# Four-layer conditioned transformer trunk: convolution mixers, window attention, differential attention

A Trainium2 kernel in Tile, and a series of changes to it. Each change is traced through the code, then its result is given.

The kernel runs four layers over 512 latent tokens and, in the first three, 256 context tokens, each layer a mixer (gated convolution, windowed attention or differential attention) followed by a convolutional feed-forward. Mixer and feed-forward weights stream from HBM through `get_w`, which splits each tile into a high and a low F32R half; `mm3` then accumulates three matmuls per product in PSUM. ScalarE and VectorE evacuate PSUM, split activations and apply softmax, norms and residuals, while GpSimd takes some elementwise work on SBUF. In `diff_attn`, Python generators (`prep`, `scores`, `values`, and the `finish` and `out_proj` fillers) are stepped in turn, so the position of each `yield` fixes the order in which instructions are emitted. Dependencies follow that emission order, and each tag's `bufs` sets how many of its tiles can be live at once.

## The kernel

This version passes the check below. Parts that the changes do not touch are left out, as marked.

~~~python
import math
from contextlib import ExitStack
import concourse.bass as bass
import concourse.tile as tile
from concourse import mybir
from concourse.masks import make_identity
F32 = mybir.dt.float32
F32R = mybir.dt.float32r
AF = mybir.ActivationFunctionType
ALU = mybir.AluOpType
AX = mybir.AxisListType
PSUM = bass.MemoryType.PSUM
P = 128
D = 1024
KC = D // P
SEQ = 512
CTX = 256
TOK = SEQ + CTX
D_FF = 2816
NF = D_FF // P
DEPTH = 4
HD = 64
EPS = 1e-6
LAM_INIT = 0.8 - 0.6 * math.exp(-0.3 * 2)
LAT = (0, SEQ, 0)
H0, H1 = (0, SEQ // 2, 0), (0, SEQ // 2, SEQ // 2)
CTXS = (1, CTX, 0)
REGIONS = (CTXS, LAT)
OFF = {0: 0, 1: SEQ}
def parts_of(regions):
    return [q for r in regions for q in ((H0, H1) if r is LAT else (r,))]
GRP = 2
class Trunk:
    def __init__(self, tc, A, out, stop=None):
        self.tc, self.nc, self.A, self.out, self.stop = tc, tc.nc, A, out, stop
        self.xside = "left"
    def plan_weights(self):
        A = self.A
        w = []
        for l in range(DEPTH):
            if l % 3 == 0:
                for g in range(KC // GRP + 1):
                    if g < KC // GRP:
                        for c in range(g * GRP, g * GRP + GRP):
                            for part in (1, 2, 0):
                                w.append(A[f"l{l}_sc_in"][part * KC + c])
                    if g > 0:
                        for c in range((g - 1) * GRP, g * GRP):
                            w.append(A[f"l{l}_sc_out"][c])
            elif l == 1:
                for grp in (2, 0, 1):
                    for kp in range(KC // 2):
                        w.append(A["l1_wa_qkv"][grp, kp])
                for c in range(KC):
                    w.append(A["l1_wa_out"][c])
            else:
                for grp in (4, 5, 2, 3, 0, 1):
                    for kp in range(KC // 2):
                        w.append(A["l2_da_qkv"][grp, kp])
                for c in range(KC):
                    w.append(A["l2_da_out"][c])
            for g in range(NF // GRP + 1):
                if g < NF // GRP:
                    for f in range(g * GRP, g * GRP + GRP):
                        w.append(A[f"l{l}_ffn_up"][NF + f])
                        w.append(A[f"l{l}_ffn_up"][f])
                if g > 0:
                    for f in range((g - 1) * GRP, g * GRP):
                        w.append(A[f"l{l}_ffn_down"][f])
        self.wplan = w
        self.wpos = 0
# ... lines 72 to 76 left out
    def _fetch(self):
        i = len(self.wraw)
        raw = self.wpool.tile([P, D], F32, name=f"wr{i}", tag="wr", bufs=self.WR)
        self.nc.sync.dma_start(raw, self.wplan[i])
        self.wraw.append(raw)
    def _split(self):
        i = len(self.wready)
        raw = self.wraw[i]
        hi = self.wpool.tile([P, D], F32R, name=f"wh{i}", tag="wh", bufs=self.WS)
        lo = self.wpool.tile([P, D], F32R, name=f"wl{i}", tag="wl", bufs=self.WS)
        self.nc.scalar.copy(hi, raw)
        self.nc.vector.tensor_tensor(lo, raw, hi.bitcast(F32), ALU.subtract)
        self.wready.append((hi, lo))
        self.wraw[i] = None
    def get_w(self, src):
        i = self.wpos
        while len(self.wraw) < min(len(self.wplan), i + self.LR):
            self._fetch()
        while len(self.wready) < min(len(self.wplan), i + self.LA + 1):
            self._split()
        assert self.wplan[i] is src or repr(self.wplan[i]) == repr(src)
        self.wpos += 1
        r = self.wready[i]
        self.wready[i] = None
        return r
    def ps(self, name):
        return self.pp.tile([P, 1024], F32, name=name, tag="ps", bufs=2)
    def pb(self, name):
        return self.pp.tile([P, 512], F32, name=name, tag="pb", bufs=4)
    def pt(self, name):
        return self.pp.tile([P, 512], F32, name=name, tag="pb", bufs=4)
    def small(self, n, name):
        return self.cp.tile([P, n], F32, name=name, tag=f"sm{n}", bufs=8)
    def ntmp(self, name, dt=F32):
        return self.cp.tile([P, SEQ], dt, name=name, tag="nt", bufs=4)
    def mm3(self, ps, wh, wl, xh, xl, first, last):
        mm = self.nc.tensor.matmul
        mm(ps, wh, xh, start=first, stop=False)
        mm(ps, wh, xl, start=False, stop=False)
        mm(ps, wl, xh, start=False, stop=last)
    def tr(self, out, x):
        self.nc.tensor.transpose(out.bitcast(F32R), x, self.identr)
    def rstd(self, v, src, n, width):
        nc = self.nc
        nc.vector.tensor_scalar(v, src, 1.0 / width, EPS, ALU.mult, ALU.add)
        r = self.small(n, "rstd")
        nc.gpsimd.tensor_tensor(r, v, self.mhalf[:, :n], ALU.pow)
        return r
    def bcast_cols(self, ps, r, n):
        for t in range(n):
            self.nc.tensor.matmul(ps[:, t * P:(t + 1) * P], r[:, t:t + 1].to_broadcast([P, P]), self.ident,
                                  start=True, stop=True)
    def setup(self, es):
        tc, nc, A = self.tc, self.nc, self.A
        self.cp = cp = es.enter_context(tc.tile_pool(name="const", bufs=1))
        self.pp = es.enter_context(tc.tile_pool(name="psum", bufs=1, space=PSUM))
        self.WR, self.WS = 3, 5
        self.wpool = es.enter_context(tc.tile_pool(name="w", bufs=1))
        pk = cp.tile([P, self.A["pack"].shape[1]], F32, name="pack")
        nc.sync.dma_start(pk, self.A["pack"])
        pos = 0
        def take(*dims):
            nonlocal pos
            n = math.prod(dims)
            v = pk[:, pos:pos + n]
            pos += n
            if len(dims) == 2:
                return v.rearrange("p (a b) -> p a b", b=dims[1])
            return v
        craw = take(KC, 2)
        self.cpair = cp.tile([P, KC, 2], F32, name="csilu")
        nc.scalar.activation(self.cpair, craw, AF.Silu)
        self.ident = cp.tile([P, P], F32, name="ident")
        make_identity(nc, self.ident)
        self.identr = cp.tile([P, P], F32R, name="identr")
        nc.vector.tensor_copy(self.identr, self.ident)
        self.ones = cp.tile([P, P], F32, name="ones")
        nc.gpsimd.memset(self.ones, 1.0)
        self.mhalf = cp.tile([P, 8], F32, name="mhalf")
        nc.gpsimd.memset(self.mhalf, -0.5)
        self.ada_b = [take(6, KC) for _ in range(DEPTH)]
        self.g1 = [take(KC) for _ in range(DEPTH)]
# ... lines 159 to 165 left out
        for l in range(DEPTH):
            for s in ((0, 1) if l < 3 else (0,)):
                self.mods[l, s] = cp.tile([P, 6, KC], F32, name=f"mod{l}_{s}")
        hL = [cp.tile([P, SEQ], F32, name=f"hL{k}") for k in range(KC)]
        self.hC2 = [cp.tile([P, 2, CTX], F32, name=f"hC{k}") for k in range(KC // 2)]
        hC = [self.hC2[k // 2][:, k % 2, :] for k in range(KC)]
        self.h = {0: hL, 1: hC}
    def load_h(self):
        for k in range(KC):
            self.nc.sync.dma_start(self.h[1][k], self.A["ctx"][k])
        for k in range(KC):
            self.nc.sync.dma_start(self.h[0][k], self.A["x"][k])
    def ada_vecs(self, l, m):
        return (0, 1) if l < 2 or (l == 2 and m < 2) else (0,)
    def ada_first(self, m):
        nc = self.nc
        acc = self.ps(f"adaf{m}")
        for k in range(KC):
            raw = self.wpool.tile([P, D], F32, name=f"adaf{m}_{k}", tag="wr", bufs=self.WR)
# ... lines 185 to 188 left out
        row = self.adap.tile([2, D], F32, name=f"adar{m}", tag="acc0", bufs=2)
# ... lines 190 to 197 left out
    def ada_mod(self, l, m):
        nc = self.nc
        vecs = self.ada_vecs(l, m)
        acc = {v: self.adap.tile([P, D], F32, name=f"acc{l}_{m}_{v}", tag=f"acc{v}", bufs=2 - v) for v in vecs}
        for k in range(KC):
            raw = self.wpool.tile([P, D], F32, name=f"adaw{l}_{m}_{k}", tag="wr", bufs=self.WR)
# ... lines 204 to 219 left out
    def ada_run(self, which):
        for l, m in which:
            yield from self.ada_mod(l, m)
    def tick(self, n):
        for _ in range(n):
            if next(self.ada, "end") == "end":
                break
    def norm_steps(self, l, s, second):
# ... lines 228 to 253 left out
        yield
        yield
        rb = pst[:, T:2 * T]
        self.bcast_cols(rb, r, nt)
        yield
        xs = []
        self.xn_next[s] = xs
        for k in range(KC):
            t1 = self.cp.tile([P, T], F32, name="nt1", tag="n1", bufs=3)
            nc.vector.scalar_tensor_tensor(t1, h[k], gsc[:, k:k + 1], rb, ALU.mult, ALU.mult)
            hi = xp.tile([P, T], F32R, name=f"xh{sid}_{off}_{k}", tag=f"xh{sid}", bufs=KC * (2 - sid))
            lo = xp.tile([P, T], F32R, name=f"xl{sid}_{off}_{k}", tag=f"xl{sid}", bufs=KC * (2 - sid))
            sh = mod[:, base, k:k + 1]
            nc.scalar.activation(hi, t1, AF.Identity, bias=sh)
            nc.vector.scalar_tensor_tensor(lo, t1, sh, hi.bitcast(F32), ALU.add, ALU.subtract)
            xs.append((hi, lo))
            if k % 2:
                yield
    def project(self, src, xn, regions, name):
        wh, wl = self.get_w(src)
        ps = self.ps(name)
        for s in parts_of(regions):
            sid, T, off = s
            o = ps[:, OFF[sid] + off:OFF[sid] + off + T]
            for k in range(KC):
                xh, xl = xn[s][k]
                w = slice(k * P, (k + 1) * P)
                self.mm3(o, wh[:, w], wl[:, w], xh, xl, k == 0, k == KC - 1)
        return ps
    def down_steps(self, units, ws, gate, parts, pools):
        nc = self.nc
        n = 0
        for part in parts:
            for oc in range(KC):
                for sid, T, off in part:
                    ps = pools[n % len(pools)]("pd")[:, :T]
                    n += 1
                    for i, u in enumerate(units):
                        xh, xl = [v[:, off:off + T] for v in u[sid]]
                        w = slice(oc * P, (oc + 1) * P)
                        self.mm3(ps, ws[i][0][:, w], ws[i][1][:, w], xh, xl, i == 0, i == len(units) - 1)
                    hk = self.h[sid][oc][:, off:off + T]
                    nc.vector.scalar_tensor_tensor(hk, ps, gate[sid][:, oc:oc + 1], hk, ALU.mult, ALU.add)
                    yield
    def down(self, units, rows, gate, streams, split=False):
        ws = [self.get_w(r) for r in rows]
        if split:
            self.boundary(units, ws, gate, parts_of(streams))
            return
        for _ in self.down_steps(units, ws, gate, [list(streams)], (self.pt, self.pb)):
            pass
    def begin(self, s):
        if self.next is None or s not in parts_of(self.next[1]):
            return iter(())
        if self.xn_next is None:
            self.close_x()
            self.open_x()
            self.xn_next = {}
        return self.norm_steps(self.next[0], s, self.next[2])
    def boundary(self, units, ws, gate, parts, before=()):
        prev = list(before)
        for s in parts:
            nrm = self.begin(s)
            for _ in self.down_steps(units, ws, gate, [[s]], (self.pt, self.pb)):
                next(nrm, None)
                for g in prev:
                    next(g, None)
            for g in prev:
                for _ in g:
                    pass
            prev = [nrm]
        for _ in prev[0]:
            pass
    def fill(self, n):
        while n and self.filler:
            if next(self.filler[0], self) is self:
                self.filler.pop(0)
            else:
                n -= 1
    def pads(self, y, streams):
        self.gp = []
        for i in range(2):
            g = y.tile([P, TOK + 4], F32, name=f"gp{i}")
            for col in (0, SEQ + 1, TOK + 2):
                self.nc.gpsimd.memset(g[:, col:col + 1], 0.0)
            self.gp.append(g)
    def taps(self, y, gp, w, b, n):
        nc = self.nc
        t = y.tile([P, TOK + 2], F32, name="cv", tag="cv", bufs=3)[:, :n]
        if b is None:
            nc.vector.tensor_scalar(t, gp[:, 1:1 + n], w[:, 1:2], 1.0, ALU.mult, ALU.mult)
        else:
            nc.vector.tensor_scalar(t, gp[:, 1:1 + n], w[:, 1:2], b, ALU.mult, ALU.add)
        nc.vector.scalar_tensor_tensor(t, gp[:, 0:n], w[:, 0:1], t, ALU.mult, ALU.add)
        nc.vector.scalar_tensor_tensor(t, gp[:, 2:2 + n], w[:, 2:3], t, ALU.mult, ALU.add)
        return t
    def unit(self, y, t, ps, streams):
        nc = self.nc
        W = sum(T for _, T, _ in streams)
        m = y.tile([P, TOK], F32, name="fm", tag="fm", bufs=2)
# ... lines 354 to 357 left out
        hi = y.tile([P, TOK], F32R, name="mh", tag="mh", bufs=2 * GRP)
        lo = y.tile([P, TOK], F32R, name="ml", tag="ml", bufs=2 * GRP)
        nc.scalar.copy(hi[:, :W], m[:, :W])
        nc.vector.tensor_tensor(lo[:, :W], m[:, :W], hi[:, :W].bitcast(F32), ALU.subtract)
        return {sid: (hi[:, OFF[sid]:OFF[sid] + T], lo[:, OFF[sid]:OFF[sid] + T]) for sid, T, _ in streams}
    def span(self, streams):
        return TOK + 1 if len(streams) == 2 else SEQ
    def pairs(self, n, up, rows, gate, streams, ticks):
        prev = None
        for g in range(n // GRP + 1):
            cur = None
            if g < n // GRP:
                fs = list(range(g * GRP, g * GRP + GRP))
                us = []
                for f in fs:
                    us.append(up(f))
                    if f < n - GRP:
                        self.tick(ticks)
                cur = (us, [rows[f] for f in fs])
            if prev is not None:
                self.down(*prev, gate, streams, split=(g == n // GRP))
            prev = cur
    def ffn(self, l, xn, streams, y, ticks=0):
        nc, A = self.nc, self.A
        n = self.span(streams)
        def up(f):
            gp = self.gp[f % 2]
            pg = self.project(A[f"l{l}_ffn_up"][NF + f], xn, streams, "pg")
            for sid, T, _ in streams:
                o = OFF[sid]
                nc.scalar.copy(gp[:, o + sid + 1:o + sid + 1 + T], pg[:, o:o + T])
            t = self.taps(y, gp, self.fcw[l][:, f, :], self.fcb[l][:, f:f + 1], n)
            nc.scalar.activation(t, t, AF.Silu)
            pa = self.project(A[f"l{l}_ffn_up"][f], xn, streams, "pa")
            return self.unit(y, t, pa, streams)
        gate = {sid: self.mods[l, sid][:, 5, :] for sid, _, _ in streams}
        self.pairs(NF, up, A[f"l{l}_ffn_down"], gate, streams, ticks)
    def conv_mixer(self, l, xn, streams, y, ticks=0):
        nc, A = self.nc, self.A
        n = self.span(streams)
        W = sum(T for _, T, _ in streams)
        win = A[f"l{l}_sc_in"]
        def up(c):
            gp = self.gp[c % 2]
            pc = self.project(win[KC + c], xn, streams, "pc")
            cs = y.tile([P, TOK], F32, name="cs", tag="fm", bufs=2)
            nc.scalar.copy(cs[:, :W], pc[:, :W])
            ph = self.project(win[2 * KC + c], xn, streams, "ph")
            for sid, T, _ in streams:
                o = OFF[sid]
                nc.vector.tensor_tensor(gp[:, o + sid + 1:o + sid + 1 + T], cs[:, o:o + T], ph[:, o:o + T], ALU.mult)
            t = self.taps(y, gp, self.scw[l][:, c, :], None, n)
            pb = self.project(win[c], xn, streams, "pb")
            return self.unit(y, t, pb, streams)
        gate = {sid: self.mods[l, sid][:, 2, :] for sid, _, _ in streams}
        self.pairs(KC, up, A[f"l{l}_sc_out"], gate, streams, ticks)
    def rope_tables(self, l, kind, yt):
        nc, A = self.nc, self.A
        cosf = yt.tile([P, SEQ // P, HD], F32, name=f"cos{l}", tag="pt", bufs=self.PT)
        nc.sync.dma_start(cosf, A["cos"])
        sinf = yt.tile([P, SEQ // P, HD], F32, name=f"sin{l}", tag="pt", bufs=self.PT)
        nc.sync.dma_start(sinf, A["sin"])
        gains = yt.tile([P, 2, 2, HD], F32, name=f"gain{l}")
        nc.sync.dma_start(gains, A[f"l{l}_gain"])
        tabs = {}
        for which, sc in (("q", HD ** -0.5), ("k", 1.0)):
# ... lines 424 to 426 left out
            gc = yt.tile([P, SEQ // P, HD], F32, name=f"gc{l}{which}")
            gs = yt.tile([P, SEQ // P, HD], F32, name=f"gs{l}{which}")
# ... lines 429 to 433 left out
    def qk_post(self, ps, n, tab, tt, out, y):
        nc = self.nc
        gain, gc, gs = tab
        sq = y.tile([P, 512], F32, name="pq", tag="pt", bufs=self.PT)[:, :n * HD]
# ... lines 438 to 441 left out
        t0 = y.tile([P, 512], F32, name="pt0", tag="pt", bufs=self.PT)[:, :n * HD]
# ... lines 443 to 449 left out
        u = y.tile([P, 512], F32, name="pu", tag="pt", bufs=self.PT)[:, :n * HD]
        nc.vector.tensor_tensor(u.rearrange("p (h d) -> p h d", d=HD), t0.rearrange("p (h d) -> p h d", d=HD),
                                gc[:, tt, None, :].to_broadcast(sh3), ALU.mult)
        w = y.tile([P, 512], F32, name="pw", tag="pt", bufs=self.PT)[:, :n * HD]
# ... lines 454 to 460 left out
    def tok_x(self, xn, tt):
        s, o = ((H0, H1, CTXS)[tt // 2], tt % 2 * P)
        return [(xh[:, o:o + P], xl[:, o:o + P]) for xh, xl in xn[s]]
# ... lines 464 to 477 left out
    def window_gqa(self, xn):
        nc, A = self.nc, self.A
        yc = self.tc.tile_pool(name="y1", bufs=1, side=self.yside)
        y = yc.__enter__()
        NT = TOK // P
        self.PT = 3
        ytc = self.tc.tile_pool(name="yt1", bufs=1, side=self.yside)
# ... lines 485 to 487 left out
        nsink = y.tile([P, 16], F32, name="nsink")
        nc.vector.tensor_scalar(nsink, sink, -1.0, None, ALU.mult)
        identr = self.identr
        kT1 = {0: y.tile([P, 4, SEQ], F32R, name="kT1L"), 1: y.tile([P, 4, CTX], F32R, name="kT1C")}
        kT2 = {0: y.tile([P, 2, SEQ], F32R, name="kT2L"), 1: y.tile([P, 2, CTX], F32R, name="kT2C")}
        vh = [y.tile([P, 256], F32R, name=f"vh{t}") for t in range(NT)]
        vl = [y.tile([P, 256], F32R, name=f"vl{t}") for t in range(NT)]
        qraw = [y.tile([P, D], F32, name=f"qraw{t}") for t in range(NT)]
        def rope_tt(tt):
            return tt if tt < SEQ // P else None
        def post_kv(tt, ps):
            nc.scalar.copy(vh[tt], ps[:, 256:512])
            nc.vector.tensor_tensor(vl[tt], ps[:, 256:512], vh[tt].bitcast(F32), ALU.subtract)
            kr = yt.tile([P, 512], F32, name="kr", tag="pt", bufs=self.PT)[:, :256]
            self.qk_post(ps[:, 0:256], 4, tabs["k"], rope_tt(tt), kr, yt)
            ks = yt.tile([P, 4, 2, HD], F32R, name="ks", tag="pt", bufs=self.PT)
            kl = yt.tile([P, 512], F32R, name="kl", tag="pt", bufs=self.PT)[:, :256]
# ... lines 505 to 518 left out
            def post_q(tt, ps, grp=grp):
                self.qk_post(ps, 8, tabs["q"], rope_tt(tt), qraw[tt][:, grp * 512:(grp + 1) * 512], yt)
# ... lines 521 to 523 left out
        mc = self.tc.tile_pool(name="mid", bufs=1, side=self.xside)
        mp = mc.__enter__()
        xb = self.open_x()
        maskf = xb.tile([P, 384], F32, name="maskf", tag="P", bufs=8)
# ... lines 528 to 532 left out
        mask = xb.tile([P, 384], F32R, name="mask")
        nc.vector.tensor_copy(mask, maskf)
        def pre(j, tt):
            half = j % 2
            qs = xb.tile([P, 4, 2, HD], F32R, name="qs", tag="qs", bufs=1)
            q3 = qraw[tt][:, j * 256:(j + 1) * 256].rearrange("p (h d) -> p h d", d=HD)
            nc.scalar.copy(qs[:, :, half, :], q3)
            nc.vector.tensor_tensor(qs[:, :, 1 - half, :], q3, qs[:, :, half, :].bitcast(F32), ALU.subtract)
            pt = self.pb("pqt")
            for i in range(4):
                self.tr(pt[:, i * P:(i + 1) * P], qs[:, i].rearrange("p a d -> p (a d)"))
            qT = xb.tile([P, 4, P], F32R, name="qT", tag="qT", bufs=2)
            nc.scalar.copy(qT, pt.rearrange("p (i t) -> p i t", i=4))
            return qT
        def keys_of(tt):
            if tt >= SEQ // P:
                return [4, 5], 0, 0
            b0, b1 = max(0, tt - 1), min(SEQ // P - 1, tt + 1)
            return list(range(b0, b1 + 1)) + [4, 5], b0, (b1 - b0 + 1) * P
        def scores(j, tt, qT, plist):
            hs = slice((j % 2) * HD, (j % 2) * HD + HD)
            keys, b0, nl = keys_of(tt)
            nk = nl + CTX
            lo0 = 512 - nl
            nm = self.small(4, "nm")
            sums = self.small(4, "sums")
            for i in range(4):
                s = self.ps("psS")
                if nl:
                    o = s[:, lo0:512]
                    m0 = (b0 - (tt - 1)) * P
                    nc.tensor.matmul(o, identr, mask[:, m0:m0 + nl], start=True, stop=False)
                    nc.tensor.matmul(o, qT[:, i, :], kT1[0][:, j, b0 * P:b0 * P + nl], start=False, stop=False)
                    nc.tensor.matmul(o, qT[hs, i, :], kT2[0][hs, j // 2, b0 * P:b0 * P + nl], start=False, stop=True)
                o = s[:, 512:768]
                nc.tensor.matmul(o, qT[:, i, :], kT1[1][:, j, :], start=True, stop=False)
                nc.tensor.matmul(o, qT[hs, i, :], kT2[1][hs, j // 2, :], start=False, stop=True)
                sv = s[:, lo0:lo0 + nk]
                hd = 4 * j + i
                nc.vector.tensor_reduce(nm[:, i:i + 1], sv, axis=AX.X, op=ALU.max, negate=True)
                nc.vector.tensor_tensor(nm[:, i:i + 1], nm[:, i:i + 1], nsink[:, hd:hd + 1], ALU.min)
                p = xb.tile([P, 640], F32, name="pP", tag="P", bufs=8)[:, :nk]
                nc.scalar.activation(p, sv, AF.Exp, bias=nm[:, i:i + 1], accum_out=sums[:, i:i + 1])
                plist.append(p)
                yield
            es = self.small(4, "es")
            nc.vector.tensor_tensor(es, nm, sink[:, 4 * j:4 * j + 4], ALU.add)
            nc.scalar.activation(es, es, AF.Exp)
            nc.vector.tensor_tensor(sums, sums, es, ALU.add)
            rs = self.small(4, "rs")
            nc.vector.reciprocal(rs, sums)
            for i in range(4):
                nc.gpsimd.tensor_scalar(plist[i], plist[i], rs[:, i:i + 1], 1.0, ALU.mult, ALU.mult)
        def values(j, tt, plist, mid):
            half = j % 2
            hs = slice(half * HD, half * HD + HD)
            keys, b0, nl = keys_of(tt)
            po = self.pb("pO")
            vs = slice((j // 2) * P, (j // 2) * P + P)
            for n, kt in enumerate(keys):
                pT = self.pt("pPT")
                for i in range(4):
                    nc.tensor.transpose(pT[:, i * P:(i + 1) * P], plist[i][:, n * P:(n + 1) * P], self.ident)
                th, tl = self.ntmp("pTh", F32R), self.ntmp("pTl", F32R)
                nc.scalar.copy(th, pT)
                nc.vector.tensor_tensor(tl, pT, th.bitcast(F32), ALU.subtract)
                self.mm3(po, vh[kt][:, vs], vl[kt][:, vs], th, tl, n == 0, n == len(keys) - 1)
                yield
            mh, ml = mid
            o = tt * P if nl else tt * P - SEQ
            pv = po[hs].rearrange("p (c t) -> p c t", c=4)
            nc.scalar.copy(mh[hs, :, o:o + P], pv)
            nc.vector.tensor_tensor(ml[hs, :, o:o + P], pv, mh[hs, :, o:o + P].bitcast(F32), ALU.subtract)
# ... lines 606 to 613 left out
        def start(u):
            pls[u] = []
            return scores(units[u][3], units[u][2], qTs.pop(u), pls[u])
        for _ in start(0):
            pass
        for u, (pr, s, tt, j, first, last) in enumerate(units):
            if first:
                mids[pr, s] = [mp.tile([P, 4, s[1]], F32R, name=f"m{x}{s[0]}", tag=f"m{x}{s[0]}", bufs=1 + s[0]) for x in "hl"]
# ... lines 622 to 625 left out
            while run:
                run = [g for g in run if next(g, self) is not self]
                n += 1
                if n == 2 and u + 2 < len(units):
                    qTs[u + 2] = pre(units[u + 2][3], units[u + 2][2])
                self.fill(1)
            if last:
                if s is CTXS:
                    ws[pr] = [self.get_w(A["l1_wa_out"][pr * 4 + c]) for c in range(4)]
                mh, ml = mids[pr, s]
                us = [{s[0]: (mh[:, c, :], ml[:, c, :])} for c in range(4)]
                if u + 1 < len(units):
                    self.filler.append(self.down_steps(us, ws[pr], gate, [[s]], (self.pb,)))
        self.fill(1000)
        self.close_x()
        yc.__exit__(None, None, None)
        self.xside = self.yside
        nrm = self.begin(CTXS)
        for _ in range(KC):
            next(nrm, None)
        self.boundary(us, ws[1], gate, (H0, H1), [nrm])
        mc.__exit__(None, None, None)
    def diff_attn(self, xn):
        nc, A = self.nc, self.A
        yc = self.tc.tile_pool(name="y2", bufs=1, side=self.yside)
        y = yc.__enter__()
        NT = TOK // P
        self.PT = 4
        ytc = self.tc.tile_pool(name="yt2", bufs=1, side=self.yside)
        dr = self.tc.tile_pool(name="vsp", bufs=1, space=bass.MemoryType.DRAM)
        vsp = dr.__enter__().tile([8, P, NT, P], F32, name="vspill")
        nlam = y.tile([P, 1], F32, name="nlam")
        kraw = [y.tile([P, D], F32, name=f"kraw{t}") for t in range(NT)]
        qraw = {}
        for t in range(4):
            qraw[0, t] = self.hC2[t].rearrange("p a t -> p (a t)")
            qraw[1, t] = y.tile([P, 512], F32, name=f"qraw1_{t}")
        yt = ytc.__enter__()
        tabs = self.rope_tables(2, "da", yt)
        lq = yt.tile([P, 4, HD], F32, name="lq", tag="pt", bufs=self.PT)
        nc.sync.dma_start(lq, A["l2_lam"])
        lp = yt.tile([P, 2, HD], F32, name="lp", tag="pt", bufs=self.PT)
# ... lines 668 to 670 left out
        nc.scalar.activation(ls, ls, AF.Exp)
        nc.vector.scalar_tensor_tensor(nlam, ls[:, 1:2], LAM_INIT, ls[:, 0:1], ALU.subtract, ALU.subtract)
        subg = self.subln
        nc.vector.tensor_scalar(subg, subg, 1.0 - LAM_INIT, None, ALU.mult)
        tts = list(range(NT))
        for grp in range(2):
            def post_v(tt, ps, grp=grp):
                vt = yt.tile([P, 4, P], F32, name="vt", tag="pt", bufs=self.PT)
                nc.scalar.copy(vt, ps.rearrange("p (h e) -> p h e", h=4))
                nc.sync.dma_start(vsp[grp * 4:grp * 4 + 4, :, tt, :].rearrange("h p e -> p h e"), vt)
            self.tok_project([A["l2_da_qkv"][4 + grp, kp] for kp in range(4)], xn, tts, post_v)
        for grp in range(2):
            def post_k(tt, ps, grp=grp):
                self.qk_post(ps, 8, tabs["k"], tt if tt < 4 else None, kraw[tt][:, grp * 512:(grp + 1) * 512], yt)
            self.tok_project([A["l2_da_qkv"][2 + grp, kp] for kp in range(4)], xn, tts, post_k)
        for grp in range(2):
            def post_q(tt, ps, grp=grp):
                self.qk_post(ps, 8, tabs["q"], tt, qraw[grp, tt], yt)
            self.tok_project([A["l2_da_qkv"][grp, kp] for kp in range(4)], xn, tts[:4], post_q)
        ytc.__exit__(None, None, None)
        self.close_x()
        mc = self.tc.tile_pool(name="mid", bufs=1, side=self.xside)
        mp = mc.__enter__()
        xb = self.open_x()
        def prep(hd, st):
            cs = slice(hd * P, (hd + 1) * P)
            vr = xb.tile([P, NT, P], F32, name="vr", tag="vr", bufs=1)
            nc.sync.dma_start(vr, vsp[hd])
            vh = xb.tile([P, NT, P], F32R, name="vh", tag="vhl", bufs=4)
            vl = xb.tile([P, NT, P], F32R, name="vl", tag="vhl", bufs=4)
            nc.scalar.copy(vh, vr)
            nc.gpsimd.tensor_tensor(vl, vr, vh.bitcast(F32), ALU.subtract)
            kT1 = [xb.tile([P, TOK], F32R, name=f"kT1_{c}", tag="kT1", bufs=4) for c in range(2)]
            kT2 = xb.tile([P, TOK], F32R, name="kT2", tag="kT2", bufs=2)
            st.update(vh=vh, vl=vl, kT1=kT1, kT2=kT2)
            yield
            for t0 in (0, 2, 4):
                ks = xb.tile([P, 2, 2, 2, HD], F32R, name="ks", tag="ks", bufs=2)
                kl = xb.tile([P, 2, P], F32R, name="kl", tag="kl", bufs=2)
                for a in range(2):
                    k3 = kraw[t0 + a][:, cs].rearrange("p (c d) -> p c d", c=2)
                    nc.scalar.copy(ks[:, a], k3[:, :, None, :].to_broadcast([P, 2, 2, HD]))
                    nc.vector.tensor_tensor(kl[:, a].rearrange("p (c d) -> p c d", c=2), k3, ks[:, a, :, 0, :].bitcast(F32), ALU.subtract)
                yield
                pt = self.pb("pkt")
                for a in range(2):
                    for c in range(2):
                        self.tr(pt[:, c * 256 + a * P:c * 256 + (a + 1) * P],
                                            ks[:, a, c].rearrange("p e d -> p (e d)"))
                for c in range(2):
                    nc.scalar.copy(kT1[c][:, t0 * P:(t0 + 2) * P], pt[:, c * 256:(c + 1) * 256])
                yield
                pt = self.pb("pkt2")
                for a in range(2):
                    self.tr(pt[:, a * P:(a + 1) * P], kl[:, a])
                nc.scalar.copy(kT2[:, t0 * P:(t0 + 2) * P], pt[:, :256])
                yield
        def qprep(hd, tt):
            st = xb.tile([P, 4, HD], F32R, name="qst", tag="qst", bufs=2)
            qc = (hd % 4) * P
            q3 = qraw[hd // 4, tt][:, qc:qc + P].rearrange("p (c d) -> p c d", c=2)
            nc.scalar.copy(st[:, 0:4:3, :], q3)
            nc.vector.tensor_tensor(st[:, 1:3, :], q3, st[:, 0:4:3, :].bitcast(F32), ALU.subtract)
            pt = self.pb("pqt")
            for c in range(2):
                self.tr(pt[:, c * P:(c + 1) * P], st[:, 2 * c:2 * c + 2].rearrange("p a d -> p (a d)"))
            qT = xb.tile([P, 2, P], F32R, name="qT", tag="qT", bufs=3)
            nc.scalar.copy(qT, pt[:, :256].rearrange("p (c t) -> p c t", c=2))
            return qT
        def scores(hd, qp, st, avs):
            kT1, kT2, s0 = st["kT1"], st["kT2"], st["s0"]
            for tt in (2 * qp, 2 * qp + 1):
                qT = qprep(hd, tt)
                yield
                s1 = self.small(1, "s1")
                sums = [s0[:, tt:tt + 1], s1]
                pts = []
                for c in range(2):
                    s = self.ps("psS")
                    hs = slice(c * HD, c * HD + HD)
                    for a, b in ((0, 512), (512, 768)):
                        nc.tensor.matmul(s[:, a:b], qT[:, c, :], kT1[c][:, a:b], start=True, stop=False)
                        nc.tensor.matmul(s[:, a:b], qT[hs, c, :], kT2[hs, a:b], start=False, stop=True)
                    nm = self.small(1, "nm")
                    nc.vector.tensor_reduce(nm, s[:, :TOK], axis=AX.X, op=ALU.max, negate=True)
                    p = xb.tile([P, TOK], F32, name="pP", tag="P", bufs=6)
                    nc.scalar.activation(p, s[:, :TOK], AF.Exp, bias=nm, accum_out=sums[c])
                    pts.append(p)
                    yield
                rs = self.small(1, "rs")
                nc.vector.reciprocal(rs, s1)
                nc.vector.scalar_tensor_tensor(rs, rs, nlam, s0[:, tt:tt + 1], ALU.mult, ALU.mult)
                nc.vector.scalar_tensor_tensor(pts[0], pts[1], rs, pts[0], ALU.mult, ALU.add)
                avs.append(pts[0])
        def values(qp, st, avs):
            vh, vl, oraw = st["vh"], st["vl"], st["oraw"]
            po = self.pb("pO")[:, :256]
            for n in range(0, NT, 2):
                pT = self.pt("pPT")
                for b in range(2):
                    for i in range(2):
                        nc.tensor.transpose(pT[:, b * 256 + i * P:b * 256 + (i + 1) * P],
                                            avs[i][:, (n + b) * P:(n + b + 1) * P], self.ident)
                th = xb.tile([P, 2, 256], F32R, name="aTh", tag="aT", bufs=4)
                tl = xb.tile([P, 2, 256], F32R, name="aTl", tag="aT", bufs=4)
                pv = pT.rearrange("p (b t) -> p b t", b=2)
                nc.scalar.copy(th, pv)
                nc.vector.tensor_tensor(tl, pv, th.bitcast(F32), ALU.subtract)
                for b in range(2):
                    t = n + b
                    self.mm3(po, vh[:, t, :], vl[:, t, :], th[:, b, :], tl[:, b, :], t == 0, t == NT - 1)
                yield
            nc.scalar.copy(oraw[:, qp * 256:(qp + 1) * 256], po)
        def finish(st, us):
            oraw, s0 = st["oraw"], st["s0"]
            sq = self.ntmp("osq")
            nc.scalar.activation(sq, oraw, AF.Square)
            yield
            pss = self.pb("oss")
            for t in range(4):
                nc.tensor.matmul(pss[:, t * P:(t + 1) * P], sq[:, t * P:(t + 1) * P], self.ones, start=True, stop=True)
            e = self.small(4, "oe")
            nc.vector.scalar_tensor_tensor(e, s0, EPS, s0, ALU.mult, ALU.mult)
            v = self.small(4, "ov")
            nc.vector.scalar_tensor_tensor(v, pss.rearrange("p (t q) -> p t q", q=P)[:, :, 0], 1.0 / P, e, ALU.mult, ALU.add)
            r = self.small(4, "rstd")
            nc.gpsimd.tensor_tensor(r, v, self.mhalf[:, :4], ALU.pow)
            yield
            yield
            pst = self.pb("ops")
            self.bcast_cols(pst, r, 4)
            on = self.ntmp("on")
            nc.vector.scalar_tensor_tensor(on, oraw, subg, pst, ALU.mult, ALU.mult)
            mh = mp.tile([P, SEQ], F32R, name="mh", tag="mh", bufs=3)
            ml = mp.tile([P, SEQ], F32R, name="ml", tag="ml", bufs=3)
            nc.scalar.copy(mh, on)
            nc.vector.tensor_tensor(ml, on, mh.bitcast(F32), ALU.subtract)
            us.append({0: (mh, ml)})
            yield
        gate = {0: self.mods[2, 0][:, 2, :]}
        states = [dict() for _ in range(8)]
        for _ in prep(0, states[0]):
            pass
        avs = {}
        def out_proj(us, hd):
            ws = [self.get_w(A["l2_da_out"][hd - 1 + i]) for i in range(2)]
            if hd < 7:
                yield from self.down_steps(us, ws, gate, [[LAT]], (self.pb,))
            else:
                self.last = (us, ws)
        def start(v):
            hd, qp = divmod(v, 2)
            st = states[hd]
            if qp == 0:
                st["s0"] = self.small(4, "s0")
                st["oraw"] = self.ntmp("oraw")
            avs[v] = []
            return scores(hd, qp, st, avs[v])
        us = []
        prepper = None
        for _ in start(0):
            pass
        for v in range(16):
            hd, qp = divmod(v, 2)
            run = [values(qp, states[hd], avs.pop(v))]
            if qp == 0 and hd < 7:
                prepper = prep(hd + 1, states[hd + 1])
            if qp == 1 and prepper is not None:
                for _ in prepper:
                    pass
                prepper = None
            if v + 1 < 16:
                run.insert(0, start(v + 1))
            while run:
                run = [g for g in run if next(g, self) is not self]
                if prepper is not None:
                    next(prepper, None)
                    next(prepper, None)
                self.fill(2)
            if qp == 1:
                self.filler.append(finish(states[hd], us))
                if hd % 2:
                    self.filler.append(out_proj(us, hd))
                    us = []
        self.fill(1000)
        dr.__exit__(None, None, None)
        self.close_x()
        yc.__exit__(None, None, None)
# ... lines 859 to 861 left out
    def run(self):
# ... lines 863 to 865 left out
        dp = es.enter_context(tc.tile_pool(name="arow", bufs=1, space=bass.MemoryType.DRAM))
        self.arow = dp.tile([12 * DEPTH, D], F32, name="adarows")
        self.plan_weights()
        adac = tc.tile_pool(name="ada", bufs=1, side=self.yside)
        self.adap = adac.__enter__()
        f1, f0 = self.ada_first(1), self.ada_first(0)
        next(f1)
        self.load_h()
        next(f0)
        next(f1)
        next(f0)
        self.ada = self.ada_run([(0, m) for m in (2, 4, 3)])
        phases = [(0, REGIONS, False), (0, REGIONS, True), (1, REGIONS, False), (1, REGIONS, True),
# ... lines 879 to 881 left out
        self.xn_next = None
        self.next = phases[0]
        for s in parts_of(REGIONS):
            for _ in self.begin(s):
                pass
        for i, (l, streams, second) in enumerate(phases):
            xn, self.xn_next = self.xn_next, None
            self.next = phases[i + 1] if i + 1 < len(phases) else None
            if l % 3 == 0 and not second:
                yc = tc.tile_pool(name=f"y{i}", bufs=1, side=self.yside)
                y = yc.__enter__()
                self.pads(y, streams)
                self.conv_mixer(l, xn, streams, y, ticks=5)
            elif not second:
                (self.window_gqa if l == 1 else self.diff_attn)(xn)
            else:
                if l % 3:
                    yc = tc.tile_pool(name=f"y{i}", bufs=1, side=self.yside)
# ... lines 900 to 903 left out
                if l in (1, 2):
                    adac = tc.tile_pool(name=f"ada{l}", bufs=1, side=self.yside)
                    self.adap = adac.__enter__()
                    self.ada = self.ada_run([(l + 1, m) for m in (1, 0, 2, 4, 3, 5)])
                self.ffn(l, xn, streams, y, ticks=4 if l == 0 else 3)
                self.tick(1000)
                if l == 0:
# ... lines 911 to 914 left out
                if l == 0:
                    adac.__exit__(None, None, None)
            if self.done(f"{'ffn' if second else 'mix'}{l}"):
                if l % 3 == 0 and not second:
                    yc.__exit__(None, None, None)
                    if l == 0:
# ... lines 921 to 929 left out
    def open_x(self):
        self.xc = self.tc.tile_pool(name="x", bufs=1, side=self.xside)
        self.xp = self.xc.__enter__()
        return self.xp
    def close_x(self):
        if self.xc is not None:
            self.xc.__exit__(None, None, None)
            self.xc = None
    @property
    def yside(self):
        return "right" if self.xside == "left" else "left"
    def done(self, name):
        return self.stop == name
def _layout(i):
# ... lines 944 to 946 left out
    C = np.ascontiguousarray
    def chan(v):
        return C(v.reshape(-1, P).T)
# ... lines 950 to 954 left out
        def cols(w):
            return C(w.reshape(KC, P, -1, P).transpose(2, 1, 0, 3).reshape(-1, P, D))
        def rows(w):
            return C(w.reshape(-1, P, D))
        def groups(w):
            return C(w.reshape(KC // 2, 2, P, -1, 512).transpose(3, 0, 2, 1, 4).reshape(-1, KC // 2, P, D))
# ... lines 961 to 972 left out
    def taps(w):
        return w.reshape(3, -1, P).transpose(2, 1, 0)
    def rep(v):
        return np.broadcast_to(v, (P,) + v.shape)
    def gain(g):
        return rep(np.stack([g, g.reshape(2, 2, HD // 4)[:, ::-1].reshape(HD)]))
    L = range(DEPTH)
# ... lines 980 to 999 left out
def kernel(**inputs):
# ... lines 1001 to 1005 left out
    A = {k: nc.dram_tensor(k, v.shape, mybir.dt.from_np(v.dtype), kind="ExternalInput").ap() for k, v in arrays.items()}
    out = nc.dram_tensor("out", (KC, P, SEQ), F32, kind="ExternalOutput").ap()
# ... lines 1008 to 1013 left out
~~~

## The check

Each version is built for the chip and then run in the instruction-level simulator with its race detector on. The run must end, and the outputs must be finite and agree with the reference within bounds. A version can fail by a data race (a PSUM bank conflict among them), a semaphore race, a deadlock, NaN or inf, wrong values, a read of memory that it has not written, or a refusal by the build. The simulator fills memory that was never written with NaN and refuses most reads of bytes that still belong to an earlier tile. Tile gives a tile its slot at its first write; tiles of one tag take their slots in the order in which the code first writes them, while other ready work may be reordered; a deadlock over slots is found when the kernel is built.

## Change 1, to the kernel above

This one passes the check and is taken as given; some later changes start from it.

~~~diff
--- before.py
+++ after.py
@@ -102,9 +102,9 @@
     def ps(self, name):
         return self.pp.tile([P, 1024], F32, name=name, tag="ps", bufs=2)
     def pb(self, name):
-        return self.pp.tile([P, 512], F32, name=name, tag="pb", bufs=4)
+        return self.pp.tile([P, 512], F32, name=name, tag="pb", bufs=2)
     def pt(self, name):
-        return self.pp.tile([P, 512], F32, name=name, tag="pb", bufs=4)
+        return self.pp.tile([P, 512], F32, name=name, tag="pt", bufs=2)
     def small(self, n, name):
         return self.cp.tile([P, n], F32, name=name, tag=f"sm{n}", bufs=8)
     def ntmp(self, name, dt=F32):
~~~

## Change 2, on top of change 1

~~~diff
--- before.py
+++ after.py
@@ -725,6 +725,12 @@
                     self.tr(pt[:, a * P:(a + 1) * P], kl[:, a])
                 nc.scalar.copy(kT2[:, t0 * P:(t0 + 2) * P], pt[:, :256])
                 yield
+            vh = xb.tile([P, NT, P], F32R, name="vh", tag="vhl", bufs=4)
+            vl = xb.tile([P, NT, P], F32R, name="vl", tag="vhl", bufs=4)
+            nc.scalar.copy(vh, vr)
+            nc.gpsimd.tensor_tensor(vl, vr, vh.bitcast(F32), ALU.subtract)
+            st.update(vh=vh, vl=vl)
+            yield
         def qprep(hd, tt):
             st = xb.tile([P, 4, HD], F32R, name="qst", tag="qst", bufs=2)
             qc = (hd % 4) * P
~~~

The change makes `prep` split `vr` into `vh` and `vl` a second time after the key loop and store the new pair in `st`. Two things are to be checked: whether the four `vhl` slots can serve two pairs per head without a cycle of waits, and whether `vr`, with its single slot, still holds the same head's data at the second split.

Each `prep` now first-writes four `vhl` tiles in the order `vh`, `vl`, `vh`, `vl`. Of the first pair, `vh` is read only by the `nc.gpsimd.tensor_tensor` beside it and `vl` by nothing: `prep` has 11 yields, and the loop calls it twice in each of seven rounds of an even `v`, so the second `st.update` runs before `values` of that head fetches `st["vh"]`. While `prep` of head `hd + 1` runs, head `hd` keeps its second pair for `values` at `qp == 1`. That is two slots; the first pair takes the other two and gives them up after its subtraction, and the second pair takes those. No wait reaches `values` of head `hd`, so there is no cycle.

`vr` is filled by `nc.sync.dma_start(vr, vsp[hd])` in the first call of `prep`. The next `prep` is created only after this one is exhausted, so the next DMA into the single slot is emitted after the second split and waits for its two reads. The second pair therefore equals the first.

Verdict: it passes the check.

Result: the version passed the check.

## Change 3, on top of change 2

~~~diff
--- before.py
+++ after.py
@@ -102,9 +102,9 @@
     def ps(self, name):
         return self.pp.tile([P, 1024], F32, name=name, tag="ps", bufs=2)
     def pb(self, name):
-        return self.pp.tile([P, 512], F32, name=name, tag="pb", bufs=2)
+        return self.pp.tile([P, 512], F32, name=name, tag="pb", bufs=4)
     def pt(self, name):
-        return self.pp.tile([P, 512], F32, name=name, tag="pt", bufs=2)
+        return self.pp.tile([P, 512], F32, name=name, tag="pb", bufs=4)
     def small(self, n, name):
         return self.cp.tile([P, n], F32, name=name, tag=f"sm{n}", bufs=8)
     def ntmp(self, name, dt=F32):
@@ -324,6 +324,13 @@
             prev = [nrm]
         for _ in prev[0]:
             pass
+    def weave(self, run, slots, every):
+        for i in range(slots):
+            for g, n in run:
+                for _ in range((i + 1) * n // slots - i * n // slots):
+                    next(g, None)
+            if (i + 1) % every == 0:
+                self.fill(1)
     def fill(self, n):
         while n and self.filler:
             if next(self.filler[0], self) is self:
@@ -745,9 +752,11 @@
             return qT
         def scores(hd, qp, st, avs):
             kT1, kT2, s0 = st["kT1"], st["kT2"], st["s0"]
-            for tt in (2 * qp, 2 * qp + 1):
-                qT = qprep(hd, tt)
-                yield
+            qTs = {0: qprep(hd, 2 * qp)}
+            yield
+            for n in range(2):
+                tt = 2 * qp + n
+                qT = qTs.pop(n)
                 s1 = self.small(1, "s1")
                 sums = [s0[:, tt:tt + 1], s1]
                 pts = []
@@ -763,6 +772,9 @@
                     nc.scalar.activation(p, s[:, :TOK], AF.Exp, bias=nm, accum_out=sums[c])
                     pts.append(p)
                     yield
+                    if n == 0 and c == 0:
+                        qTs[1] = qprep(hd, tt + 1)
+                        yield
                 rs = self.small(1, "rs")
                 nc.vector.reciprocal(rs, s1)
                 nc.vector.scalar_tensor_tensor(rs, rs, nlam, s0[:, tt:tt + 1], ALU.mult, ALU.mult)
@@ -771,21 +783,27 @@
         def values(qp, st, avs):
             vh, vl, oraw = st["vh"], st["vl"], st["oraw"]
             po = self.pb("pO")[:, :256]
-            for n in range(0, NT, 2):
-                pT = self.pt("pPT")
-                for b in range(2):
-                    for i in range(2):
-                        nc.tensor.transpose(pT[:, b * 256 + i * P:b * 256 + (i + 1) * P],
-                                            avs[i][:, (n + b) * P:(n + b + 1) * P], self.ident)
-                th = xb.tile([P, 2, 256], F32R, name="aTh", tag="aT", bufs=4)
-                tl = xb.tile([P, 2, 256], F32R, name="aTl", tag="aT", bufs=4)
-                pv = pT.rearrange("p (b t) -> p b t", b=2)
-                nc.scalar.copy(th, pv)
-                nc.vector.tensor_tensor(tl, pv, th.bitcast(F32), ALU.subtract)
-                for b in range(2):
-                    t = n + b
-                    self.mm3(po, vh[:, t, :], vl[:, t, :], th[:, b, :], tl[:, b, :], t == 0, t == NT - 1)
-                yield
+            ts = []
+            for n in range(0, NT + 2, 2):
+                if n < NT:
+                    pT = self.pt("pPT")
+                    for b in range(2):
+                        for i in range(2):
+                            nc.tensor.transpose(pT[:, b * 256 + i * P:b * 256 + (i + 1) * P],
+                                                avs[i][:, (n + b) * P:(n + b + 1) * P], self.ident)
+                    th = xb.tile([P, 2, 256], F32R, name="aTh", tag="aT", bufs=4)
+                    tl = xb.tile([P, 2, 256], F32R, name="aTl", tag="aT", bufs=4)
+                    pv = pT.rearrange("p (b t) -> p b t", b=2)
+                    nc.scalar.copy(th, pv)
+                    nc.vector.tensor_tensor(tl, pv, th.bitcast(F32), ALU.subtract)
+                    ts.append((th, tl))
+                    yield
+                if n:
+                    th, tl = ts.pop(0)
+                    for b in range(2):
+                        t = n - 2 + b
+                        self.mm3(po, vh[:, t, :], vl[:, t, :], th[:, b, :], tl[:, b, :], t == 0, t == NT - 1)
+                    yield
             nc.scalar.copy(oraw[:, qp * 256:(qp + 1) * 256], po)
         def finish(st, us):
             oraw, s0 = st["oraw"], st["s0"]
@@ -838,21 +856,18 @@
             pass
         for v in range(16):
             hd, qp = divmod(v, 2)
-            run = [values(qp, states[hd], avs.pop(v))]
+            run = [(values(qp, states[hd], avs.pop(v)), 7)]
             if qp == 0 and hd < 7:
                 prepper = prep(hd + 1, states[hd + 1])
+            if v + 1 < 16:
+                run.insert(0, (start(v + 1), 7))
+            if prepper is not None:
+                run.append((prepper, 6))
+            self.weave(run, 12, 2)
             if qp == 1 and prepper is not None:
                 for _ in prepper:
                     pass
                 prepper = None
-            if v + 1 < 16:
-                run.insert(0, start(v + 1))
-            while run:
-                run = [g for g in run if next(g, self) is not self]
-                if prepper is not None:
-                    next(prepper, None)
-                    next(prepper, None)
-                self.fill(2)
             if qp == 1:
                 self.filler.append(finish(states[hd], us))
                 if hd % 2:
~~~

The change rejoins the `pb` and `pt` tags, pipelines `scores` and `values`, and steps them with `prepper` through `weave`. Two things are to be checked: whether `prep` has written all of the next head's `kT1` and `kT2` before that head's `scores` reads them, and whether seven calls within `weave` run `scores` and `values` to their ends.

`prep` yields once after its first split, three times for each `t0` in `(0, 2, 4)`, and once after the last split. At `v == 0` `weave` gives it six calls: the split, all of `t0 = 0`, then `ks`/`kl` and the `kT1` copy of `t0 = 2`. Head 1 then has `kT1` columns 0 to 511. Nothing drains `prepper` there, since the drain needs `qp == 1` and now stands after `weave`.

At `v == 1` `run` holds head 1's `scores`, then `values`, then `prepper`. Seven calls over 12 slots fall in slots 1, 3, 5, 6, 8, 10 and 11; six fall in 1, 3, 5, 7, 9 and 11. Slot 1 issues `qprep`, then the `kT2` copy of `t0 = 2`. In slot 3 `scores` goes first and multiplies by `kT1[0][:, 512:768]`. The copy that fills those columns is `prepper`'s ninth call, in slot 5.

`scores` and `values` have six yields each, so seven calls do end both. The read of unwritten `kT1` stands, and a chip would also multiply by foreign bytes.

Verdict: it reads memory that it has not written, or goes out of bounds.

Result: the version read memory that it had not written, or went out of bounds.

~~~text
RuntimeError: Attempt to read data for sbuf tensor kT1_0_21105 (id: 2370) accessed memory that's potentially conflicting with
  - acc2_0_1_14526 (line 201, 
~~~

## Change 4, to the kernel above

~~~diff
--- before.py
+++ after.py
@@ -324,6 +324,13 @@
             prev = [nrm]
         for _ in prev[0]:
             pass
+    def weave(self, run, slots, every):
+        for i in range(slots):
+            for g, n in run:
+                for _ in range((i + 1) * n // slots - i * n // slots):
+                    next(g, None)
+            if (i + 1) % every == 0:
+                self.fill(1)
     def fill(self, n):
         while n and self.filler:
             if next(self.filler[0], self) is self:
@@ -739,9 +746,11 @@
             return qT
         def scores(hd, qp, st, avs):
             kT1, kT2, s0 = st["kT1"], st["kT2"], st["s0"]
-            for tt in (2 * qp, 2 * qp + 1):
-                qT = qprep(hd, tt)
-                yield
+            qTs = {0: qprep(hd, 2 * qp)}
+            yield
+            for n in range(2):
+                tt = 2 * qp + n
+                qT = qTs.pop(n)
                 s1 = self.small(1, "s1")
                 sums = [s0[:, tt:tt + 1], s1]
                 pts = []
@@ -757,6 +766,9 @@
                     nc.scalar.activation(p, s[:, :TOK], AF.Exp, bias=nm, accum_out=sums[c])
                     pts.append(p)
                     yield
+                    if n == 0 and c == 0:
+                        qTs[1] = qprep(hd, tt + 1)
+                        yield
                 rs = self.small(1, "rs")
                 nc.vector.reciprocal(rs, s1)
                 nc.vector.scalar_tensor_tensor(rs, rs, nlam, s0[:, tt:tt + 1], ALU.mult, ALU.mult)
@@ -765,21 +777,27 @@
         def values(qp, st, avs):
             vh, vl, oraw = st["vh"], st["vl"], st["oraw"]
             po = self.pb("pO")[:, :256]
-            for n in range(0, NT, 2):
-                pT = self.pt("pPT")
-                for b in range(2):
-                    for i in range(2):
-                        nc.tensor.transpose(pT[:, b * 256 + i * P:b * 256 + (i + 1) * P],
-                                            avs[i][:, (n + b) * P:(n + b + 1) * P], self.ident)
-                th = xb.tile([P, 2, 256], F32R, name="aTh", tag="aT", bufs=4)
-                tl = xb.tile([P, 2, 256], F32R, name="aTl", tag="aT", bufs=4)
-                pv = pT.rearrange("p (b t) -> p b t", b=2)
-                nc.scalar.copy(th, pv)
-                nc.vector.tensor_tensor(tl, pv, th.bitcast(F32), ALU.subtract)
-                for b in range(2):
-                    t = n + b
-                    self.mm3(po, vh[:, t, :], vl[:, t, :], th[:, b, :], tl[:, b, :], t == 0, t == NT - 1)
-                yield
+            ts = []
+            for n in range(0, NT + 2, 2):
+                if n < NT:
+                    pT = self.pt("pPT")
+                    for b in range(2):
+                        for i in range(2):
+                            nc.tensor.transpose(pT[:, b * 256 + i * P:b * 256 + (i + 1) * P],
+                                                avs[i][:, (n + b) * P:(n + b + 1) * P], self.ident)
+                    th = xb.tile([P, 2, 256], F32R, name="aTh", tag="aT", bufs=4)
+                    tl = xb.tile([P, 2, 256], F32R, name="aTl", tag="aT", bufs=4)
+                    pv = pT.rearrange("p (b t) -> p b t", b=2)
+                    nc.scalar.copy(th, pv)
+                    nc.vector.tensor_tensor(tl, pv, th.bitcast(F32), ALU.subtract)
+                    ts.append((th, tl))
+                    yield
+                if n:
+                    th, tl = ts.pop(0)
+                    for b in range(2):
+                        t = n - 2 + b
+                        self.mm3(po, vh[:, t, :], vl[:, t, :], th[:, b, :], tl[:, b, :], t == 0, t == NT - 1)
+                    yield
             nc.scalar.copy(oraw[:, qp * 256:(qp + 1) * 256], po)
         def finish(st, us):
             oraw, s0 = st["oraw"], st["s0"]
@@ -832,21 +850,18 @@
             pass
         for v in range(16):
             hd, qp = divmod(v, 2)
-            run = [values(qp, states[hd], avs.pop(v))]
+            run = [(values(qp, states[hd], avs.pop(v)), 7)]
             if qp == 0 and hd < 7:
                 prepper = prep(hd + 1, states[hd + 1])
+            if v + 1 < 16:
+                run.insert(0, (start(v + 1), 7))
+            if prepper is not None:
+                run.append((prepper, 6))
+            self.weave(run, 12, 2)
             if qp == 1 and prepper is not None:
                 for _ in prepper:
                     pass
                 prepper = None
-            if v + 1 < 16:
-                run.insert(0, start(v + 1))
-            while run:
-                run = [g for g in run if next(g, self) is not self]
-                if prepper is not None:
-                    next(prepper, None)
-                    next(prepper, None)
-                self.fill(2)
             if qp == 1:
                 self.filler.append(finish(states[hd], us))
                 if hd % 2:
~~~

The change pipelines `scores` and `values` by one step and replaces the round-robin loop of `diff_attn` with `weave`, which steps them beside `prepper`. Two things are to be checked: whether the four `aT` slots cover the pairs that `ts` keeps open, and whether every column of `kT1` and `kT2` is written before the first `scores` of that head reads it.

`values` first-writes a `th`/`tl` pair, appends it to `ts` and yields; the next trip writes the following pair and only then pops the older one for `mm3`. At most two pairs are open, four `aT` tiles. The third pair is written after the first pair's `mm3` was emitted, so four slots cover it.

`prep` yields once after the `vh`/`vl` split and three times per `t0`, ten in all. At `v == 0` `weave` calls it six times, ending with the `kT1` copy of `t0 = 2`: `kT1` has columns 0 to 511 and `kT2` 0 to 255. No drain follows, since `qp` is 0.

At `v == 1` `scores` of head 1 stands first in `run` and is called in slots 1, 3, 5 and on; `prepper` stands last, in slots 1, 3, 5, 7, 9 and 11. Slot 1 adds `kT2` columns 256 to 511. In slot 3 `scores` makes its second call before `prepper`'s eighth and reads `kT1[0][:, 512:768]`. Those columns are first written by the ninth call, in slot 5, so the matmul reads memory that holds no key of head 1.

Verdict: it reads memory that it has not written, or goes out of bounds.

Result: the version read memory that it had not written, or went out of bounds.

~~~text
RuntimeError: Attempt to read data for sbuf tensor kT1_0_21101 (id: 2368) accessed memory that's potentially conflicting with
  - acc2_0_1_14526 (line 201, 
~~~

## Change 5, on top of change 1

This one passes the check and is taken as given; later changes start from it.

~~~diff
--- before.py
+++ after.py
@@ -324,6 +324,13 @@
             prev = [nrm]
         for _ in prev[0]:
             pass
+    def weave(self, run, slots, every):
+        for i in range(slots):
+            for g, n in run:
+                for _ in range((i + 1) * n // slots - i * n // slots):
+                    next(g, None)
+            if (i + 1) % every == 0:
+                self.fill(1)
     def fill(self, n):
         while n and self.filler:
             if next(self.filler[0], self) is self:
~~~

## Change 6, on top of change 5

~~~diff
--- before.py
+++ after.py
@@ -102,9 +102,9 @@
     def ps(self, name):
         return self.pp.tile([P, 1024], F32, name=name, tag="ps", bufs=2)
     def pb(self, name):
-        return self.pp.tile([P, 512], F32, name=name, tag="pb", bufs=2)
+        return self.pp.tile([P, 512], F32, name=name, tag="pb", bufs=4)
     def pt(self, name):
-        return self.pp.tile([P, 512], F32, name=name, tag="pt", bufs=2)
+        return self.pp.tile([P, 512], F32, name=name, tag="pb", bufs=4)
     def small(self, n, name):
         return self.cp.tile([P, n], F32, name=name, tag=f"sm{n}", bufs=8)
     def ntmp(self, name, dt=F32):
@@ -703,14 +703,9 @@
             cs = slice(hd * P, (hd + 1) * P)
             vr = xb.tile([P, NT, P], F32, name="vr", tag="vr", bufs=1)
             nc.sync.dma_start(vr, vsp[hd])
-            vh = xb.tile([P, NT, P], F32R, name="vh", tag="vhl", bufs=4)
-            vl = xb.tile([P, NT, P], F32R, name="vl", tag="vhl", bufs=4)
-            nc.scalar.copy(vh, vr)
-            nc.gpsimd.tensor_tensor(vl, vr, vh.bitcast(F32), ALU.subtract)
             kT1 = [xb.tile([P, TOK], F32R, name=f"kT1_{c}", tag="kT1", bufs=4) for c in range(2)]
             kT2 = xb.tile([P, TOK], F32R, name="kT2", tag="kT2", bufs=2)
-            st.update(vh=vh, vl=vl, kT1=kT1, kT2=kT2)
-            yield
+            st.update(kT1=kT1, kT2=kT2)
             for t0 in (0, 2, 4):
                 ks = xb.tile([P, 2, 2, 2, HD], F32R, name="ks", tag="ks", bufs=2)
                 kl = xb.tile([P, 2, P], F32R, name="kl", tag="kl", bufs=2)
@@ -732,6 +727,12 @@
                     self.tr(pt[:, a * P:(a + 1) * P], kl[:, a])
                 nc.scalar.copy(kT2[:, t0 * P:(t0 + 2) * P], pt[:, :256])
                 yield
+            vh = xb.tile([P, NT, P], F32R, name="vh", tag="vhl", bufs=4)
+            vl = xb.tile([P, NT, P], F32R, name="vl", tag="vhl", bufs=4)
+            nc.scalar.copy(vh, vr)
+            nc.gpsimd.tensor_tensor(vl, vr, vh.bitcast(F32), ALU.subtract)
+            st.update(vh=vh, vl=vl)
+            yield
         def qprep(hd, tt):
             st = xb.tile([P, 4, HD], F32R, name="qst", tag="qst", bufs=2)
             qc = (hd % 4) * P
@@ -746,9 +747,11 @@
             return qT
         def scores(hd, qp, st, avs):
             kT1, kT2, s0 = st["kT1"], st["kT2"], st["s0"]
-            for tt in (2 * qp, 2 * qp + 1):
-                qT = qprep(hd, tt)
-                yield
+            qTs = {0: qprep(hd, 2 * qp)}
+            yield
+            for n in range(2):
+                tt = 2 * qp + n
+                qT = qTs.pop(n)
                 s1 = self.small(1, "s1")
                 sums = [s0[:, tt:tt + 1], s1]
                 pts = []
@@ -764,6 +767,9 @@
                     nc.scalar.activation(p, s[:, :TOK], AF.Exp, bias=nm, accum_out=sums[c])
                     pts.append(p)
                     yield
+                    if n == 0 and c == 0:
+                        qTs[1] = qprep(hd, tt + 1)
+                        yield
                 rs = self.small(1, "rs")
                 nc.vector.reciprocal(rs, s1)
                 nc.vector.scalar_tensor_tensor(rs, rs, nlam, s0[:, tt:tt + 1], ALU.mult, ALU.mult)
@@ -772,21 +778,27 @@
         def values(qp, st, avs):
             vh, vl, oraw = st["vh"], st["vl"], st["oraw"]
             po = self.pb("pO")[:, :256]
-            for n in range(0, NT, 2):
-                pT = self.pt("pPT")
-                for b in range(2):
-                    for i in range(2):
-                        nc.tensor.transpose(pT[:, b * 256 + i * P:b * 256 + (i + 1) * P],
-                                            avs[i][:, (n + b) * P:(n + b + 1) * P], self.ident)
-                th = xb.tile([P, 2, 256], F32R, name="aTh", tag="aT", bufs=4)
-                tl = xb.tile([P, 2, 256], F32R, name="aTl", tag="aT", bufs=4)
-                pv = pT.rearrange("p (b t) -> p b t", b=2)
-                nc.scalar.copy(th, pv)
-                nc.vector.tensor_tensor(tl, pv, th.bitcast(F32), ALU.subtract)
-                for b in range(2):
-                    t = n + b
-                    self.mm3(po, vh[:, t, :], vl[:, t, :], th[:, b, :], tl[:, b, :], t == 0, t == NT - 1)
-                yield
+            ts = []
+            for n in range(0, NT + 2, 2):
+                if n < NT:
+                    pT = self.pt("pPT")
+                    for b in range(2):
+                        for i in range(2):
+                            nc.tensor.transpose(pT[:, b * 256 + i * P:b * 256 + (i + 1) * P],
+                                                avs[i][:, (n + b) * P:(n + b + 1) * P], self.ident)
+                    th = xb.tile([P, 2, 256], F32R, name="aTh", tag="aT", bufs=4)
+                    tl = xb.tile([P, 2, 256], F32R, name="aTl", tag="aT", bufs=4)
+                    pv = pT.rearrange("p (b t) -> p b t", b=2)
+                    nc.scalar.copy(th, pv)
+                    nc.vector.tensor_tensor(tl, pv, th.bitcast(F32), ALU.subtract)
+                    ts.append((th, tl))
+                    yield
+                if n:
+                    th, tl = ts.pop(0)
+                    for b in range(2):
+                        t = n - 2 + b
+                        self.mm3(po, vh[:, t, :], vl[:, t, :], th[:, b, :], tl[:, b, :], t == 0, t == NT - 1)
+                    yield
             nc.scalar.copy(oraw[:, qp * 256:(qp + 1) * 256], po)
         def finish(st, us):
             oraw, s0 = st["oraw"], st["s0"]
@@ -839,21 +851,18 @@
             pass
         for v in range(16):
             hd, qp = divmod(v, 2)
-            run = [values(qp, states[hd], avs.pop(v))]
-            if qp == 0 and hd < 7:
-                prepper = prep(hd + 1, states[hd + 1])
-            if qp == 1 and prepper is not None:
+            run = [(values(qp, states[hd], avs.pop(v)), 7)]
+            if (v == 0 or qp == 1) and hd + 1 + qp < 8:
+                prepper = prep(hd + 1 + qp, states[hd + 1 + qp])
+            if v + 1 < 16:
+                run.insert(0, (start(v + 1), 7))
+            if prepper is not None:
+                run.append((prepper, 5 if v else 10))
+            self.weave(run, 12, 2)
+            if qp == 0 and prepper is not None:
                 for _ in prepper:
                     pass
                 prepper = None
-            if v + 1 < 16:
-                run.insert(0, start(v + 1))
-            while run:
-                run = [g for g in run if next(g, self) is not self]
-                if prepper is not None:
-                    next(prepper, None)
-                    next(prepper, None)
-                self.fill(2)
             if qp == 1:
                 self.filler.append(finish(states[hd], us))
                 if hd % 2:
~~~

The change rejoins the PSUM tags, moves the `vh`/`vl` split to the end of `prep`, pipelines `scores` and `values`, and starts `prep` earlier under `weave`. Two things are to be checked: whether the `kT1`, `kT2` and `vhl` slots are released in time for `prep` of head `hd + 2`, and whether each `prepper` is exhausted before its head's `scores` begins.

`prep` of head `hd + 2` starts at `v = 2 * hd + 1`. Head `hd`'s last `scores` is the one for that same `v`, and it was stepped to its end one iteration earlier: it has six yields and `weave` gives it seven calls. So only head `hd + 1` still holds `kT1` and `kT2`; two heads fill the four and two slots. The `vh`/`vl` split is now the tenth call of `prep`. Five calls fall in `v = 2 * hd + 1` and five in the next iteration, by which time `values` of head `hd` has ended. The four `vhl` slots then serve heads `hd + 1` and `hd + 2`.

`prep` has ten yields. At `v == 0` head 1's `prepper` gets ten calls and is drained at once, because `qp` is 0; its `scores` starts at `v == 1`. Every other one is drained at the end of `v = 2 * hd + 2`, and `scores` of head `hd + 2` is first stepped at `v = 2 * hd + 3`. All 768 columns are written by then, and no new `prepper` replaces an unfinished one.

Verdict: it passes the check.

Result: the version passed the check.

## Change 7, on top of change 5

~~~diff
--- before.py
+++ after.py
@@ -102,9 +102,9 @@
     def ps(self, name):
         return self.pp.tile([P, 1024], F32, name=name, tag="ps", bufs=2)
     def pb(self, name):
-        return self.pp.tile([P, 512], F32, name=name, tag="pb", bufs=2)
+        return self.pp.tile([P, 512], F32, name=name, tag="pb", bufs=4)
     def pt(self, name):
-        return self.pp.tile([P, 512], F32, name=name, tag="pt", bufs=2)
+        return self.pp.tile([P, 512], F32, name=name, tag="pb", bufs=4)
     def small(self, n, name):
         return self.cp.tile([P, n], F32, name=name, tag=f"sm{n}", bufs=8)
     def ntmp(self, name, dt=F32):
@@ -746,9 +746,11 @@
             return qT
         def scores(hd, qp, st, avs):
             kT1, kT2, s0 = st["kT1"], st["kT2"], st["s0"]
-            for tt in (2 * qp, 2 * qp + 1):
-                qT = qprep(hd, tt)
-                yield
+            qTs = {0: qprep(hd, 2 * qp)}
+            yield
+            for n in range(2):
+                tt = 2 * qp + n
+                qT = qTs.pop(n)
                 s1 = self.small(1, "s1")
                 sums = [s0[:, tt:tt + 1], s1]
                 pts = []
@@ -764,6 +766,9 @@
                     nc.scalar.activation(p, s[:, :TOK], AF.Exp, bias=nm, accum_out=sums[c])
                     pts.append(p)
                     yield
+                    if n == 0 and c == 0:
+                        qTs[1] = qprep(hd, tt + 1)
+                        yield
                 rs = self.small(1, "rs")
                 nc.vector.reciprocal(rs, s1)
                 nc.vector.scalar_tensor_tensor(rs, rs, nlam, s0[:, tt:tt + 1], ALU.mult, ALU.mult)
@@ -772,21 +777,27 @@
         def values(qp, st, avs):
             vh, vl, oraw = st["vh"], st["vl"], st["oraw"]
             po = self.pb("pO")[:, :256]
-            for n in range(0, NT, 2):
-                pT = self.pt("pPT")
-                for b in range(2):
-                    for i in range(2):
-                        nc.tensor.transpose(pT[:, b * 256 + i * P:b * 256 + (i + 1) * P],
-                                            avs[i][:, (n + b) * P:(n + b + 1) * P], self.ident)
-                th = xb.tile([P, 2, 256], F32R, name="aTh", tag="aT", bufs=4)
-                tl = xb.tile([P, 2, 256], F32R, name="aTl", tag="aT", bufs=4)
-                pv = pT.rearrange("p (b t) -> p b t", b=2)
-                nc.scalar.copy(th, pv)
-                nc.vector.tensor_tensor(tl, pv, th.bitcast(F32), ALU.subtract)
-                for b in range(2):
-                    t = n + b
-                    self.mm3(po, vh[:, t, :], vl[:, t, :], th[:, b, :], tl[:, b, :], t == 0, t == NT - 1)
-                yield
+            ts = []
+            for n in range(0, NT + 2, 2):
+                if n < NT:
+                    pT = self.pt("pPT")
+                    for b in range(2):
+                        for i in range(2):
+                            nc.tensor.transpose(pT[:, b * 256 + i * P:b * 256 + (i + 1) * P],
+                                                avs[i][:, (n + b) * P:(n + b + 1) * P], self.ident)
+                    th = xb.tile([P, 2, 256], F32R, name="aTh", tag="aT", bufs=4)
+                    tl = xb.tile([P, 2, 256], F32R, name="aTl", tag="aT", bufs=4)
+                    pv = pT.rearrange("p (b t) -> p b t", b=2)
+                    nc.scalar.copy(th, pv)
+                    nc.vector.tensor_tensor(tl, pv, th.bitcast(F32), ALU.subtract)
+                    ts.append((th, tl))
+                    yield
+                if n:
+                    th, tl = ts.pop(0)
+                    for b in range(2):
+                        t = n - 2 + b
+                        self.mm3(po, vh[:, t, :], vl[:, t, :], th[:, b, :], tl[:, b, :], t == 0, t == NT - 1)
+                    yield
             nc.scalar.copy(oraw[:, qp * 256:(qp + 1) * 256], po)
         def finish(st, us):
             oraw, s0 = st["oraw"], st["s0"]
@@ -839,21 +850,18 @@
             pass
         for v in range(16):
             hd, qp = divmod(v, 2)
-            run = [values(qp, states[hd], avs.pop(v))]
-            if qp == 0 and hd < 7:
-                prepper = prep(hd + 1, states[hd + 1])
+            run = [(values(qp, states[hd], avs.pop(v)), 7)]
+            if (v == 0 or qp == 1) and hd + 1 + qp < 8:
+                prepper = prep(hd + 1 + qp, states[hd + 1 + qp])
+            if v + 1 < 16:
+                run.insert(0, (start(v + 1), 7))
+            if prepper is not None:
+                run.append((prepper, 6))
+            self.weave(run, 12, 2)
             if qp == 1 and prepper is not None:
                 for _ in prepper:
                     pass
                 prepper = None
-            if v + 1 < 16:
-                run.insert(0, start(v + 1))
-            while run:
-                run = [g for g in run if next(g, self) is not self]
-                if prepper is not None:
-                    next(prepper, None)
-                    next(prepper, None)
-                self.fill(2)
             if qp == 1:
                 self.filler.append(finish(states[hd], us))
                 if hd % 2:
~~~

The change rejoins the PSUM tags, pipelines `scores` and `values` under `weave`, and starts `prep` for head `hd + 2` when `qp` is 1. Two things are to be checked: whether the `vhl` slots allow `prep` to write `vh` and `vl` that early, and whether every `prepper`, the one made at `v == 0` included, finishes before its head's `scores` reads `kT1` and `kT2`.

`prep` writes `vh` and `vl` in its first call, which `weave` makes in slot 1. At `v = 2 * hd + 1` the four `vhl` slots hold the pairs of heads `hd` and `hd + 1`, so the new `vh` waits for `values` of head `hd`. No step of that `values` needs anything from the waiting `prep`, and other ready work may move ahead, so the wait ends and no circle closes.

At `v == 0` `prepper = prep(1, states[1])` in effect, and it gets six calls: the split, three for `t0 = 0`, then `ks`/`kl` and the `kT1` copy of `t0 = 2`. Head 1 has `kT1` columns 0 to 511 and `kT2` columns 0 to 255. The drain needs `qp == 1` and is passed over. At `v == 1` the condition holds through `qp == 1`, and `prepper` is rebound to the `prep` of head 2. Head 1's generator, four yields short, is never called again.

In that same `weave`, head 1's `scores` makes its second call in slot 3. Its first matmul uses written `kT1` columns; its second reads `kT2[hs, a:b]` with columns 0 to 511, of which 256 to 511 are never written.

Verdict: it reads memory that it has not written, or goes out of bounds.

Result: the version read memory that it had not written, or went out of bounds.

~~~text
RuntimeError: Attempt to read data for sbuf tensor kT2_21103 (id: 2370) accessed memory that's potentially conflicting with
  - kT1L_9493 (line 498, 
~~~
